# A change to a kernel

A Trainium2 kernel in raw Bass for eight cores. Each change is traced through the code before it is run; then its result is given, and at the end why.

## The inputs

From the reference program:

~~~python
D_MODEL = 1024
BATCH = 1
SEQ = 512
DEPTH = 2
CHUNK = 64
N_MEM = 256
N_MIXERS = 4
EPS = 1e-6
ROPE_THETA = 10000.0
A_EXPAND = 128
A_HEADS = D_MODEL // A_EXPAND
A_KDIM = A_EXPAND
A_VDIM = D_MODEL // A_HEADS
A_WIDTH = A_HEADS * A_KDIM
B_KERNEL = 31
B_WIDTH = D_MODEL
C_HEAD_DIM = 64
C_Q_HEADS = D_MODEL // C_HEAD_DIM
C_GROUP = 8
C_KV_HEADS = C_Q_HEADS // C_GROUP
C_WINDOW = 128
C_WINDOW_CHUNKS = C_WINDOW // CHUNK
C_Q_WIDTH = C_Q_HEADS * C_HEAD_DIM
C_KV_WIDTH = C_KV_HEADS * C_HEAD_DIM
D_HEAD_DIM = 64
D_HEADS = D_MODEL // D_HEAD_DIM
D_WIDTH = D_HEADS * D_HEAD_DIM
D_QBLOCK = 128
X_HEADS = 4
X_HEAD_DIM = 128
X_WIDTH = X_HEADS * X_HEAD_DIM
MIX_WIDTH = D_MODEL
OUT_IN = MIX_WIDTH + X_WIDTH
A_IN = 4 * A_WIDTH + X_WIDTH
B_IN = 2 * B_WIDTH + X_WIDTH
C_IN = C_Q_WIDTH + 2 * C_KV_WIDTH + X_WIDTH
D_IN = 3 * D_WIDTH + D_HEADS + X_WIDTH
FFN_HIDDEN = -(-8 * D_MODEL // (3 * 256)) * 256
kernel_name = "hybrid_interleaved_streaming_trunk"
~~~

The reference program's inputs, by name, type and shape, before any split over the cores:

~~~text
x: float32 [1, 512, 1024]
mem: float32 [1, 256, 1024]
positions: int32 [1, 512]
norm_mix_g: float32 [2, 1024]
norm_ffn_g: float32 [2, 1024]
w_out: float32 [2, 1536, 1024]
xattn_w_kv: float32 [2, 1024, 1024]
ffn_w_gu: float32 [2, 1024, 5632]
ffn_w_down: float32 [2, 2816, 1024]
mem_norm_g: float32 [1024]
final_norm_g: float32 [1024]
a_w_in: float32 [1, 1024, 4608]
a_b_in: float32 [1, 4608]
a_lb_table: float32 [3, 1024]
a_onorm_g: float32 [1, 128]
b_w_in: float32 [1, 1024, 2560]
b_b_in: float32 [1, 2560]
b_dw_w: float32 [1, 31, 1024]
b_dw_b: float32 [1, 1024]
b_ln_g: float32 [1, 1024]
b_ln_b: float32 [1, 1024]
c_w_in: float32 [0, 1024, 1792]
c_b_in: float32 [0, 1792]
c_sinks: float32 [0, 16]
d_w_in: float32 [0, 1024, 3600]
d_b_in: float32 [0, 3600]
~~~

## The kernel

This version passes the check below. Parts that the changes do not touch are left out, as marked.

~~~python
from contextlib import ExitStack
import numpy as np
import concourse.bass as bass
from concourse import mybir
F32 = mybir.dt.float32
F32R = mybir.dt.float32r
U32 = mybir.dt.uint32
ALU = mybir.AluOpType
ACT = mybir.ActivationFunctionType
AX_X = mybir.AxisListType.X
NCORES = 8
P = 128
EPS = 1e-6
S, D, M = 512, 1024, 256
OWN = S // NCORES
KT = D // P
XH = 4
XW = XH * P
MT = M // P
NH = D // P
FH = 2816
NB = FH // 256
TAPS = 31
NLB = 3
TILES = 4
PRIOR = (TILES - 1) * P
LEVELS = 8
XSCALE = float(P) ** -0.5
BLK = 512
CHUNK = 4 * BLK
STAGES = (("i", 4), ("q", 4), ("fz", 4), ("xq0", 2), ("kv0", 4), ("g", 4), ("keys1a", 1), ("out0", 6), ("keys1b", 1),
          ("gu0", 2 * NB), ("down0", NB), ("vals1", 2), ("conv", 6), ("xq1", 2), ("conv3", 2), ("out1", 6), ("gu1", 2 * NB),
          ("down1", NB))
NCH = sum(n for _, n in STAGES)
STORED = {}
for _name, _n in STAGES:
    STORED[_name] = sum(n for _, n in STAGES[:[name for name, _ in STAGES].index(_name)])
USES = [(name, n, STORED[name]) for name, n in STAGES]
USES[[name for name, _ in STAGES].index("vals1")] = ("vals1a", 1, STORED["vals1"])
USES.insert([name for name, _, _ in USES].index("out1"), ("vals1b", 1, STORED["vals1"] + 1))
_names = [name for name, _, _ in USES]
_at, _to = _names.index("conv3"), _names.index("xq1")
USES.insert(_to, USES.pop(_at))
FIRST, STORE = {}, []
# ... lines 45 to 52 stand in the diff
    RAW, (RAW + 1, RAW + 2, RAW + 3), (RAW + 4, RAW + 5), RAW + 6, RAW + 7, RAW + 8, RAW + 10)
VALUE_SLOT = RAW + 9
AT_VALUE = FIRST["xq0"]
AT_STATE = FIRST["g"] + 1
AT_OUT = FIRST["gu0"] + 3
AT_REST = FIRST["gu0"] + 9
ROWS_END = FIRST["conv"] + 2
AT_ROW0 = FIRST["conv"] + 21
AT_BIAS = FIRST["conv"] + 17
AT_MEM = FIRST["conv"] + 23
AT_ROW2 = FIRST["conv"] + 20
AT_ROW1 = FIRST["conv"] + 22
AT_KEY = FIRST["conv"] + 26
ADDED = {AT_VALUE: VALUE_SLOT, AT_STATE: MIX_SLOT, AT_STATE + 1: ROW_SLOTS[0], AT_STATE + 2: ROW_SLOTS[1], AT_OUT: ROW_SLOTS[2],
         AT_REST: REST_SLOT, AT_ROW0: ROW_SLOTS[0], AT_BIAS: BIAS_SLOT, AT_MEM: MEM_SLOTS[0], AT_MEM + 1: MEM_SLOTS[1],
         AT_ROW2: ROW_SLOTS[2], AT_ROW1: ROW_SLOTS[1], AT_KEY: KEY_SLOT}
FETCHES = list(range(NCH))
FETCHES.insert(FIRST["conv"] + 2, FETCHES.pop(FIRST["vals1b"]))
SLOT, _held = [None] * NCH, list(range(RAW))
for _n in FETCHES:
    if _n == FIRST["out1"]:
        _held.append(SLOT[FIRST["vals1b"]])
    if _n in ADDED:
        _slot = ADDED[_n]
    else:
        _slot = _held.pop(0)
        while _slot == MIX_SLOT or _slot == VALUE_SLOT and _n > FIRST["out0"] + 1 or _slot in ROW_SLOTS and ROWS_END <= _n < AT_ROW0:
            _slot = _held.pop(0)
    if _n != FIRST["vals1b"]:
        _held.append(_slot)
    SLOT[_n] = _slot
# ... lines 84 to 89 stand in the diff
COL, NCOL = {}, 0
for _name, _n in (("mix0", KT), ("mix1", KT), ("ffn0", KT), ("ffn1", KT), ("mem", KT), ("fz", NH), ("q", NH), ("xq0", XH),
                  ("xq1", XH), ("lb", NLB * NH), ("a_on", 1), ("lng", KT), ("lnb", KT), ("dwb", KT), ("dw", TAPS * KT),
                  ("valid", TILES)):
    COL[_name] = NCOL
    NCOL += _n
MAIN, MEM0, FFN0, MIX1, FFN1, FINAL = 0, 4, 6, 7, 8, 9
GAIN = ["mix0"] * TILES + ["mem"] * MT + ["ffn0", "mix1", "ffn1"]
OUT_ORDER = [4, 5, 0, 1, 2, 3]
TAP_CUT = 16
SUMS = (0, 2, 1, 3, 5, 4, 6, 7)
SUMMED = {r: i + 1 for i, r in enumerate(SUMS)}
MEAN_STEPS = ((0, 6), (6, 7), (7, 8))
def build():
    nc = bass.Bass("TRN2", target_bir_lowering=False, dynamic_dma_scratch_size=1024)
    dram = lambda name, shape, kind="ExternalInput": nc.dram_tensor(name, shape, F32, kind=kind).ap()
    weights = dram("weights", [NCH, P, CHUNK])
    xw = dram("xw", [TILES, P, D])
    mem = dram("mem", [MT, P, D])
    cst_in = dram("cst", [P, NCOL])
    rows_in = dram("rows", [1, 5 * D])
    out = dram("out", [OWN, D], "ExternalOutput")
    with ExitStack() as ctx:
        where = [nc.sbuf_base + (-nc.sbuf_base) % 64]
        def place(name, shape, dt=F32, at=None):
            size = 4
            for n in shape[1:]:
                size *= n
            if at is None:
                at = where[0]
                where[0] += size + (-size) % 32
            return nc.alloc_sbuf_tensor_at(name, shape, dt, offset=at)
        def sem(name):
            return ctx.enter_context(nc.semaphore(name))
        ident = place("ident", [P, P])
        fold = place("fold", [P, P])
        at_mask = where[0]
        mask = place("mask", [P, LEVELS - 1, P // 2])
        dw_rows = place("dw_rows", [P, KT, TAPS], at=at_mask)
        cst = place("cst_sb", [P, NCOL])
        small = place("small", [P, 160])
        at_xg = where[0]
        xg = place("xg", [P, 2, BLK])
        at_bias = where[0]
        bias_rows = place("bias_rows", [P, 2 * D])
        at_memH = where[0]
        memH = place("memH", [P, KT, M], F32R)
        at_memL = where[0]
        memL = place("memL", [P, KT, M], F32R)
        at_keys = where[0]
        keysT = place("keysT", [P, XH, M])
        vals = place("vals", [P, MT, XW])
        x = place("x", [P, D])
        at_raw = where[0]
        raw = place("raw", [P, RAW, CHUNK])
        wL = place("wL", [P, RAW, CHUNK], F32R, at=at_raw)
        wH = place("wH", [P, HI, CHUNK], F32R)
        at_hn = where[0]
        hnH = place("hnH", [P, TILES, KT, P], F32R)
        hnL = place("hnL", [P, TILES, KT, P], F32R)
        at_v = where[0]
        v = place("v", [P, TILES, D])
        at_f = where[0]
        fm = place("fm", [P, NH, P])
        at_k = where[0]
        kb = place("kb", [P, NH, P])
        at_q = where[0]
        qb = place("qb", [P, NH, P])
        at_sig = where[0]
        mrow = place("mrow", [P, MT, D])
        sig = place("sig", [P, 2, TILES * P], at=at_sig)
        at_mix = where[0]
        nkd = place("nkd", [P, 2, PRIOR], at=at_mix)
        kdT = place("kdT", [P, 2, PRIOR], at=at_mix + 3072)
        run = place("run", [P, 2, PRIOR + 8], at=at_mix + 6144)
# ... lines 165 to 189 left out
        actH = place("actH", [P, 2 * NB, P], F32R, at=at_hn)
        actL = place("actL", [P, 2 * NB, P], F32R, at=at_hn + 11 * KB)
# ... lines 192 to 206 left out
        raw_slots, lo_slots = [raw[:, i, :] for i in range(RAW)], [wL[:, i, :] for i in range(RAW)]
# ... lines 208 to 217 left out
        act1 = place("act1", [P, 2 * NB, P], F32R, at=at_hn)
# ... lines 219 to 228 left out
        n_sq, n_ms, n_root, n_scaled, n_tr, n_gain, n_hi, n_lo = (sem("n_" + n) for n in (
            "sq", "ms", "root", "scaled", "tr", "gain", "hi", "lo"))
# ... lines 231 to 241 left out
        o_acc, o_sq, o_ms, o_root, o_gated, o_tr, o_hi, o_lo = (sem("o_" + n) for n in (
            "acc", "sq", "ms", "root", "gated", "tr", "hi", "lo"))
# ... lines 244 to 246 left out
        c_glu, c_sig, c_u, c_tr, c_ub, c_prod_pool, c_prod_dve, c_prod_act, c_sum, c_done = (sem("c_" + n) for n in (
            "glu", "sig", "u", "tr", "ub", "prod_pool", "prod_dve", "prod_act", "sum", "done"))
        ln_sum, ln_cent, ln_sq, ln_part, ln_scaled, ln_var, ln_ms, ln_root, ln_norm, ln_silu, ln_hi, ln_lo = (sem("ln_" + n) for n in (
            "sum", "cent", "sq", "part", "scaled", "var", "ms", "root", "norm", "silu", "hi", "lo"))
# ... lines 251 to 258 left out
        CONV = [FIRST["conv"], FIRST["conv"] + 2, FIRST["conv"] + 4, FIRST["conv3"]]
# ... lines 260 to 301 left out
        def row_window(r, w):
            u = ub[:, r, OWN - TAPS + 1 + w.start:]
            return bass.AP(tensor=u.tensor, offset=u.offset, ap=[list(u.ap[0]), [1, OWN], [1, w.stop - w.start]])
# ... lines 305 to 307 left out
        def part(n, b):
            w = slice(b * BLK, (b + 1) * BLK)
            return wH[:, PLACE[n] % HI, w], lo_slots[SLOT[n]][:, w]
        def whole(n, b):
            return raw_slots[SLOT[n]][:, b * BLK:(b + 1) * BLK]
        def stat_tile(n, b):
            w = slice(b * P, (b + 1) * P)
            return wH[:, PLACE[n] % HI, w], lo_slots[SLOT[n]][:, w]
# ... lines 316 to 318 left out
        def _(sp):
# ... lines 320 to 353 left out
            for n in FETCHES[2:]:
# ... lines 355 to 363 left out
                if n == FIRST["down1"]:
# ... lines 365 to 371 left out
        def _(pool):
# ... lines 373 to 408 left out
            pool.wait_ge(lo_ready, PLACE[FIRST["i"] + 3] + 1)
# ... lines 410 to 420 left out
        def _(act):
            A = nc.scalar.activation
            def hi(n):
                i = PLACE[n]
                act.wait_ge(landed[SLOT[n]], 16 * HELD[n])
                if i >= HI:
                    act.wait_ge(chunk_done, SPLIT[i - HI] + 1)
                A(wH[:, i % HI, :], raw_slots[SLOT[n]], ACT.Copy).then_inc(hi_ready, 1)
            def ahead(n):
                if n in PLACE and PLACE[n] + AHEAD < len(SPLIT):
                    hi(SPLIT[PLACE[n] + AHEAD])
# ... lines 432 to 477 left out
            hi(0)
            square(1)
            root(1)
            hi(1)
# ... lines 482 to 487 left out
            hi(2)
# ... lines 489 to 520 left out
                    if h >= 2:
                        act.wait_ge(kd_done, h - 1)
                    A(sig[:, h % 2, :], ps[:, h % 2, :], ACT.Sigmoid, bias=c1("fz", h)).then_inc(z_sig, 1)
                    if h == 0:
                        query(1)
                    if h:
                        decay_copy(h - 1)
            for c in range(2):
                ahead(FIRST["xq0"] + c)
                if c == 0:
                    decay_copy(NH - 1)
            act.wait_ge(st_acc, NH)
            A(state[:, :, :], heads(2), ACT.Copy).then_inc(st_done, 1)
            act.wait_ge(chunk_done, FIRST["xq0"] + 2)
            A(xqrow[:, :], ps[:, 0, :], ACT.Copy).then_inc(xq_row, 1)
            for c in range(4):
                ahead(FIRST["kv0"] + c)
                if c == 0:
                    act.wait_ge(xq_tr, 1)
                    for h in range(XH):
                        A(xqT[:, h, :], ps[:, 1, h * P:(h + 1) * P], ACT.Identity, bias=c1("xq0", h)).then_inc(xq_done, 1)
                if c < 2:
                    keys_copy(FIRST["kv0"] + c, c, c)
                if c == 3:
                    values_copy(FIRST["kv0"] + 3)
                if c == 2:
                    softmax_exp(0, P)
            for c in range(4):
                ahead(FIRST["g"] + c)
                if c == 0:
                    act.wait_ge(pt_tr, 1)
                    A(probT[:, :, :, :], ps[:, 2:4, :], ACT.Copy).then_inc(pt_copy, 1)
                if c == 1:
                    act.wait_ge(xo_acc, 1)
                    A(mixH[:, KT:, :], ps[:, 4, :].rearrange("p (h t) -> p h t", t=P), ACT.Copy).then_inc(xo_hi, 1)
                if c == 2:
                    act.wait_ge(g_row, 1)
                    A(gate[:, 0:BLK], gate[:, 0:BLK], ACT.Silu).then_inc(g_done, 1)
                if c == 3:
                    act.wait_ge(o_acc, 1)
                    A(junk[:, :], ps[:, 2:4, :], ACT.Square).then_inc(o_sq, 1)
                    table_for(ACT.Sqrt)
                    act.wait_ge(o_ms, 1)
                    A(sm(ORT, 0, NH), sm(OMS, 0, NH), ACT.Sqrt).then_inc(o_root, 1)
            table_for(ACT.Silu)
            act.wait_ge(g_row, 2)
            A(gate[:, BLK:D], gate[:, BLK:D], ACT.Silu).then_inc(g_done, 1)
            ahead(FIRST["keys1a"])
            keys_copy(FIRST["keys1a"], 0, 5)
            for half in range(2):
                act.wait_ge(o_tr, half + 1)
                A(mixH[:, 4 * half:4 * half + 4, :], ps[:, 6 + half, :].rearrange("p (h t) -> p h t", t=P), ACT.Copy,
                  scale=c1("a_on")).then_inc(o_hi, 1)
            for c in range(5):
                ahead(FIRST["out0"] + c)
            def hidden_hi(j):
                act.wait_ge(act_tr[0], j + 1)
                A(actH[:, 2 * j:2 * j + 2, :], ps[:, 4 + j % 2, 0:256].rearrange("p (k t) -> p k t", t=P),
                  ACT.Copy).then_inc(act_hi[0], 1)
            norm_hi(FFN0)
            ahead(FIRST["keys1b"] - 1)
            ahead(FIRST["keys1b"])
            keys_copy(FIRST["keys1b"], 1, 5)
            square(FFN0)
            ahead(FIRST["gu0"])
            root(FFN0)
            act.wait_ge(n_root, FFN0 + 1)
            for j in range(NB):
                if j:
                    ahead(FIRST["gu0"] + 2 * j)
                ahead(FIRST["gu0"] + 2 * j + 1)
                act.wait_ge(chunk_done, FIRST["gu0"] + 2 * j + 2)
                if j >= 2:
                    act.wait_ge(h_done[0], j - 1)
                A(silu0[:, j % 2, :], ps[:, j % 4, 0:256], ACT.Silu, scale=sm(RT, FFN0)).then_inc(h_silu[0], 1)
# ... lines 596 to 613 stand in the diff
                A(ub[:, 2 * j:2 * j + 2, :], ps[:, 4 + j % 2, 0:256].rearrange("p (k t) -> p k t", t=P), ACT.Copy).then_inc(c_ub, 1)
            def unit_sigmoid(j):
                if j == 0:
                    table_for(ACT.Sigmoid)
                act.wait_ge(c_glu, j + 1)
                A(glu[:, j % 2, 0:256], glu[:, j % 2, 0:256], ACT.Sigmoid).then_inc(c_sig, 1)
            def conv_taps(r, to, first, last):
                act.wait_ge(c_ub, r // 2 + 1)
                for t in range(first, last):
                    ins = A(to[:, :, t], ub[:, r, OWN - TAPS + 1 + t:2 * OWN - TAPS + 1 + t], ACT.Copy, scale=c1("dw", t * KT + r))
                if last == TAPS:
                    ins.then_inc(c_prod_act, 1)
            unit_sigmoid(0)
            unit_copy(0)
            conv_taps(1, rows_act[:, 0, :, :], 0, 15)
            unit_sigmoid(1)
            conv_taps(1, rows_act[:, 0, :, :], 15, 26)
            unit_copy(1)
            conv_taps(1, rows_act[:, 0, :, :], 26, TAPS)
            conv_taps(3, rows_act[:, 1, :, :], 0, 9)
            unit_sigmoid(2)
            conv_taps(3, rows_act[:, 1, :, :], 9, 20)
            unit_copy(2)
            conv_taps(3, rows_act[:, 1, :, :], 20, TAPS)
            act.wait_ge(c_sum, SUMMED[2])
            conv_taps(4, rows_dve, 0, 4)
            unit_sigmoid(3)
            conv_taps(4, rows_dve, 4, 12)
            unit_copy(3)
            conv_taps(4, rows_dve, 12, 26)
            act.wait_ge(chunk_done, FIRST["xq1"] + 2)
            A(halves[:, 0, :], ps[:, 6, :], ACT.Copy, scale=sm(RT, MIX1)).then_inc(xq_row, 1)
            conv_taps(4, rows_dve, 26, TAPS)
            act.wait_ge(xq_tr, 2)
            for h in range(XH):
                A(xqT1[:, h, :], ps[:, 7, h * P + OWN:(h + 1) * P], ACT.Identity, bias=c1("xq1", h)).then_inc(xq_done, 1)
            table_for(ACT.Exp)
            hi(FIRST["out1"] + 2)
            softmax_exp(1, OWN)
            act.wait_ge(s_rcp, 1)
            for h in range(XH):
                ins = A(prob1[0:OWN, h, :], prob1[0:OWN, h, :], ACT.Copy, scale=small[0:OWN, ERCP + h:ERCP + h + 1])
            ins.then_inc(s_norm, 1)
            values_copy(FIRST["vals1b"])
            act.wait_ge(pt_tr, 2)
            A(probT1[:, :, :, :], ps[:, 0, :], ACT.Copy).then_inc(pt_copy, 1)
            act.wait_ge(ln_cent, 1)
            A(ysq[:, :, :], y[:, :, :], ACT.Square).then_inc(ln_sq, 1)
            table_for(ACT.Sqrt)
            act.wait_ge(xo_blank, 1)
            act.wait_ge(xo_acc, 2)
            A(xo1[:, :, 0:OWN], ps[:, 1, 0:XH * OWN].rearrange("p (h t) -> p h t", t=OWN), ACT.Copy).then_inc(xo_hi, 1)
            act.wait_ge(ln_ms, 1)
            A(yrstd[:, :], yrstd[:, :], ACT.Sqrt).then_inc(ln_root, 1)
            table_for(ACT.Silu)
            for half in range(2):
                ks = slice(4 * half, 4 * half + 4)
                act.wait_ge(ln_norm, half + 1)
                A(yn[:, ks, :], y[:, ks, :], ACT.Silu).then_inc(ln_silu, 1)
            for half in range(2):
                ks = slice(4 * half, 4 * half + 4)
                act.wait_ge(ln_silu, half + 1)
                A(mix1[:, ks, 0:OWN], yn[:, ks, :], ACT.Copy).then_inc(ln_hi, 1)
            def evacuate():
                act.wait_ge(chunk_done, FIRST["out1"] + 6)
                A(halves[:, 0, :], ps[:, 6, :], ACT.Copy).then_inc(r_out, 1)
            hi(FIRST["out1"] + 3)
            hi(FIRST["out1"] + 4)
            for c in range(2, 6):
                ahead(FIRST["out1"] + c)
            evacuate()
            table_for(ACT.Sqrt)
            norm_hi(FFN1)
            ahead(FIRST["gu1"])
            square(FFN1)
            ahead(FIRST["gu1"] + 1)
            root(FFN1)
            table_for(ACT.Silu)
            def gate_up(j):
                act.wait_ge(chunk_done, FIRST["gu1"] + 2 * j + 2)
# ... lines 694 to 705 left out
            for j in range(1, NB + 1):
                after = FIRST["gu1"] + 2 * j
# ... lines 708 to 715 left out
            for c in range(2, NB):
                ahead(FIRST["down1"] + c)
# ... lines 718 to 732 left out
        def _(dve):
# ... lines 734 to 739 left out
            def lo(n):
                i = PLACE[n]
                dve.wait_ge(hi_ready, i + 1)
                if n == FIRST["i"]:
                    dve.wait_ge(own_done, 1)
                if n == FIRST["i"] + 1:
                    dve.wait_ge(v_acc, 1)
                V.tensor_tensor(lo_slots[SLOT[n]], raw_slots[SLOT[n]], wH[:, i % HI, :].bitcast(F32), ALU.subtract).then_inc(lo_ready, 1)
            def ahead(n):
                if n in PLACE and PLACE[n] + AHEAD < len(SPLIT):
                    lo(SPLIT[PLACE[n] + AHEAD])
# ... lines 751 to 813 left out
            lo(0)
            norm_gain(1)
            mean(2)
            lo(1)
# ... lines 818 to 825 left out
            lo(2)
# ... lines 827 to 871 left out
            def level(lv):
# ... lines 873 to 876 left out
                else:
# ... lines 878 to 880 left out
                    at = sum(D >> m for m in range(1, lv - 1))
# ... lines 882 to 886 left out
                    if lv < LEVELS - 1:
                        V.tensor_tensor(Be, Be, T[:, :, 1:2].broadcast_to([P, nb, L]), ALU.mult)
                        at = sum(D >> m for m in range(1, lv))
# ... lines 890 to 896 left out
                    later = lambda t: t.rearrange("p h (n two l) -> p h n two l", two=2, l=L)[:, :, :, 1, :]
                    V.copy_predicated(later(att[:, :, :]), mask[:, lv - 1, :].rearrange("p (n l) -> p n l", l=L).bitcast(U32)
                                      .unsqueeze(1).broadcast_to([P, NH, P // (2 * L), L]),
                                      ps[:, 6 + lv % 2, :].rearrange("p (h n l) -> p h n l", h=NH, l=L)).then_inc(lv_taken, 1)
            def gate_row(half):
                dve.wait_ge(chunk_done, FIRST["g"] + 2 * half + 2)
                V.tensor_tensor(gate[:, half * BLK:(half + 1) * BLK], ps[:, half, :],
                                bias_rows[:, D + half * BLK:D + (half + 1) * BLK], ALU.add).then_inc(g_row, 1)
            def attention_out():
                dve.wait_ge(xo_hi, 1)
                V.tensor_tensor(mixL[:, KT:, :], ps[:, 4, :].rearrange("p (h t) -> p h t", t=P), mixH[:, KT:, :].bitcast(F32),
                                ALU.subtract).then_inc(xo_lo, 1)
            for c in range(2):
                ahead(FIRST["xq0"] + c)
                level(c)
            for c in range(4):
                ahead(FIRST["kv0"] + c)
                if c == 2:
                    softmax_max(0, P)
                level(2 + c)
                if c == 2:
                    softmax_norm(0, P)
            ahead(FIRST["g"])
            level(6)
            ahead(FIRST["g"] + 1)
            level(7)
            gate_row(0)
            attention_out()
            ahead(FIRST["g"] + 2)
            ahead(FIRST["g"] + 3)
            dve.wait_ge(o_sq, 1)
            link(V.reduce_sum(sm(OSS, 0, NH), junk[:, :].rearrange("p (h d) -> p h d", d=P), AX_X))
            link(V.tensor_scalar(sm(OMS, 0, NH), sm(OSS, 0, NH), 1.0 / P, EPS, ALU.mult, ALU.add))
            V.reciprocal(sm(OMS, 0, NH), sm(OMS, 0, NH)).then_inc(o_ms, 1)
            dve.wait_ge(o_root, 1)
            link(V.tensor_tensor(gated[:, :, :], heads(2), sm(ORT, 0, NH).unsqueeze(2).broadcast_to([P, NH, P]), ALU.mult))
            gate_row(1)
            dve.wait_ge(g_done, 2)
            V.tensor_tensor(gated[:, :, :], gated[:, :, :], gate[:, :].rearrange("p (h d) -> p h d", d=P),
                            ALU.mult).then_inc(o_gated, 1)
            ahead(FIRST["keys1a"])
            for half in range(2):
                dve.wait_ge(o_hi, half + 1)
                ks = slice(4 * half, 4 * half + 4)
                V.scalar_tensor_tensor(out=mixL[:, ks, :], in0=ps[:, 6 + half, :].rearrange("p (h t) -> p h t", t=P),
                                       scalar=c1("a_on"), in1=mixH[:, ks, :].bitcast(F32),
                                       op0=ALU.mult, op1=ALU.subtract).then_inc(o_lo, 1)
            for c in range(5):
                ahead(FIRST["out0"] + c)
            def renew(bank, folded=False):
                for half in range(2):
                    if folded:
                        dve.wait_ge(r_fold, half + 1)
                    w = slice(half * BLK, (half + 1) * BLK)
                    V.tensor_tensor(x[:, w], ps[:, bank + half, :], x[:, w], ALU.add).then_inc(x_new, 1)
            dve.wait_ge(chunk_done, FIRST["keys1b"])
            renew(0)
            norm_gain(FFN0)
            norm_lo(FFN0)
            ahead(FIRST["keys1b"] - 1)
            ahead(FIRST["keys1b"])
            mean(FFN0)
            def hidden_lo(j):
                dve.wait_ge(act_hi[0], j + 1)
                ks = slice(2 * j, 2 * j + 2)
                V.tensor_tensor(actL[:, ks, :], ps[:, 4 + j % 2, 0:256].rearrange("p (k t) -> p k t", t=P),
                                actH[:, ks, :].bitcast(F32), ALU.subtract).then_inc(act_lo[0], 1)
            for j in range(NB):
                ahead(FIRST["gu0"] + 2 * j)
                ahead(FIRST["gu0"] + 2 * j + 1)
                dve.wait_ge(h_silu[0], j + 1)
                if j >= 2:
                    dve.wait_ge(act_tr[0], j - 1)
                V.scalar_tensor_tensor(out=hid0[:, j % 2, :], in0=ps[:, j % 4, 256:512], scalar=sm(RT, FFN0), in1=silu0[:, j % 2, :],
                                       op0=ALU.mult, op1=ALU.mult).then_inc(h_done[0], 1)
# ... lines 972 to 990 stand in the diff
            def unit_rows(j):
                dve.wait_ge(chunk_done, CONV[j] + 2)
                if j >= 2:
                    dve.wait_ge(c_u, j - 1)
                V.scalar_tensor_tensor(out=glu[:, j % 2, :], in0=ps[:, j % 2, :], scalar=sm(RT, MIX1),
                                       in1=bias_rows[:, j * BLK:(j + 1) * BLK], op0=ALU.mult, op1=ALU.add).then_inc(c_glu, 1)
            def unit(j):
                dve.wait_ge(c_sig, j + 1)
                if j >= 2:
                    dve.wait_ge(c_tr, j - 1)
                V.scalar_tensor_tensor(out=urow[:, j % 2, :], in0=glu[:, j % 2, 256:], scalar=c1("valid"), in1=glu[:, j % 2, 0:256],
                                       op0=ALU.mult, op1=ALU.mult).then_inc(c_u, 1)
            def conv_products(r, to, w=slice(0, TAPS)):
                dve.wait_ge(c_ub, r // 2 + 1)
                dve.wait_ge(dw_turned, 1)
                V.tensor_tensor(to[:, :, w], row_window(r, w), row_weights(r, w), ALU.mult).then_inc(c_prod_dve, 1)
            def tap_sum(r, src, produced):
                dve.wait_ge(*produced)
                V.reduce_sum(y[:, r, :], src, AX_X).then_inc(c_sum, 1)
            dwb = cst[:, COL["dwb"]:COL["dwb"] + KT].unsqueeze(2).broadcast_to([P, KT, OWN])
            def add_bias(first, last):
                dve.wait_ge(c_sum, max(SUMMED[r] for r in range(first, last)))
                V.tensor_tensor(y[:, first:last, :], y[:, first:last, :], dwb[:, first:last, :], ALU.add).then_inc(c_done, 1)
            unit_rows(0)
            unit(0)
            conv_products(0, rows_dve)
            unit_rows(1)
            unit(1)
            tap_sum(0, rows_dve[:, :, :], (c_prod_dve, 1))
            dve.wait_ge(c_sum, SUMMED[0])
            conv_products(2, rows_dve)
            unit_rows(2)
            unit(2)
            tap_sum(2, rows_dve[:, :, :], (c_prod_dve, 2))
            tap_sum(1, rows_act[:, 0, :, :], (c_prod_act, 1))
            unit_rows(3)
            unit(3)
            tap_sum(3, rows_act[:, 1, :, :], (c_prod_act, 2))
            dve.wait_ge(c_sum, SUMMED[1])
            conv_products(6, rows_act[:, 0, :, :])
            tap_sum(5, rows_pool[:, :, :], (c_prod_pool, 1))
            tap_sum(4, rows_dve[:, :, :], (c_prod_act, 3))
            add_bias(0, 6)
            softmax_max(1, OWN)
            tap_sum(6, rows_act[:, 0, :, :], (c_prod_dve, 3))
            add_bias(6, 7)
            dve.wait_ge(s_exp, 2 * XH)
            V.reciprocal(small[0:OWN, ERCP:ERCP + XH], small[0:OWN, ESUM:ESUM + XH]).then_inc(s_rcp, 1)
            tap_sum(7, rows_act[:, 1, :, :], (c_prod_pool, 2))
            add_bias(7, 8)
            columns_of = lambda name: cst[:, COL[name]:COL[name] + KT].unsqueeze(2).broadcast_to([P, KT, OWN])
            wide = lambda t: t.unsqueeze(1).broadcast_to([P, KT, OWN])
            dve.wait_ge(ln_sum, 1)
            V.tensor_tensor(y[:, :, :], y[:, :, :], wide(ps[:, 4, 0:OWN]), ALU.subtract).then_inc(ln_cent, 1)
            dve.wait_ge(ln_sq, 1)
            V.reduce_sum(ypart[:, :], ysq[:, :, :].rearrange("p k t -> p t k"), AX_X).then_inc(ln_part, 1)
            V.tensor_tensor(y[:, :, :], y[:, :, :], columns_of("lng"), ALU.mult).then_inc(ln_scaled, 1)
            dve.wait_ge(ln_var, 1)
            link(V.tensor_scalar(yrstd[:, :], ps[:, 4, OWN:P], EPS, None, ALU.add))
            V.reciprocal(yrstd[:, :], yrstd[:, :]).then_inc(ln_ms, 1)
            dve.wait_ge(ln_scaled, 1)
            dve.wait_ge(ln_root, 1)
            for half in range(2):
                ks = slice(4 * half, 4 * half + 4)
                link(V.tensor_tensor(y[:, ks, :], y[:, ks, :], wide(yrstd[:, :])[:, ks, :], ALU.mult))
                V.tensor_tensor(y[:, ks, :], y[:, ks, :], columns_of("lnb")[:, ks, :], ALU.add).then_inc(ln_norm, 1)
            lo(FIRST["out1"] + 2)
            for half in range(2):
                ks = slice(4 * half, 4 * half + 4)
                dve.wait_ge(ln_hi, half + 1)
                V.tensor_tensor(mix1[:, ks, OWN:P], yn[:, ks, :], mix1[:, ks, 0:OWN].bitcast(F32), ALU.subtract).then_inc(ln_lo, 1)
            def evacuate():
                dve.wait_ge(chunk_done, FIRST["out1"] + 6)
                V.tensor_copy(halves[:, 1, :], ps[:, 7, :]).then_inc(r_out_dve, 1)
            lo(FIRST["out1"] + 3)
            lo(FIRST["out1"] + 4)
            for c in range(2, 4):
                ahead(FIRST["out1"] + c)
# ... lines 1069 to 1072 left out
            ahead(FIRST["gu1"] - 2)
            ahead(FIRST["gu1"] - 1)
# ... lines 1075 to 1090 left out
            ahead(FIRST["gu1"])
            ahead(FIRST["gu1"] + 1)
            for j in range(1, NB + 1):
                after = FIRST["gu1"] + 2 * j
# ... lines 1095 to 1100 left out
            hidden_lo1(NB - 1)
            for c in range(2, NB):
                ahead(FIRST["down1"] + c)
# ... lines 1104 to 1118 left out
        def _(pe):
            mm = nc.tensor.matmul
            def ready(n, b=0):
                if b == 0:
                    pe.wait_ge(lo_ready, PLACE[n] + 1)
# ... lines 1124 to 1175 left out
            def prior_rows(t):
                wide = lambda k: part(FIRST["i"] + k // 4, k % 4)
                for k in range(KT):
                    if k % 4 == 0:
                        pe.wait_ge(n_hi, 2 * t + k // 4 + 1)
                        pe.wait_ge(hi_ready, PLACE[FIRST["i"] + k // 4] + 1)
                    mm(ps[:, t, :], hnH[:, t, k, :], wide(k)[0], start=(k == 0), stop=False)
                for k in range(KT):
                    if k % 4 == 0:
                        pe.wait_ge(lo_ready, PLACE[FIRST["i"] + k // 4] + 1)
# ... lines 1186 to 1347 left out
            for h in range(NH):
                to = heads(2)[:, h, :]
                mm(to, att[:, h, :], v[:, v_at(0), h * P:(h + 1) * P], start=True, stop=False)
                ins = mm(to, qb[:, h, :], state[:, h, :], start=False, stop=True)
            ins.then_inc(o_acc, 1)
            main_rows(FIRST["g"] + 3, 3, 1, main)
            def gated_turn():
                pe.wait_ge(o_gated, 1)
                for half in range(2):
                    for h in range(4):
                        ins = nc.tensor.transpose(ps[:, 6 + half, h * P:(h + 1) * P], gated[:, 4 * half + h, :], ident[:, :])
                    ins.then_inc(o_tr, 1)
            def pairs(n, pair, bank, product, a, first, last):
                for kk in range(2):
                    for b in range(2):
                        ready(n, 2 * kk + b)
                        ins = product(ps[:, bank + b, :], a(2 * pair + kk), part(n, 2 * kk + b), first and kk == 0, last and kk == 1)
                ins.then_inc(chunk_done, 1)
            keys(FIRST["keys1a"], 5)
            gated_turn()
            pe.wait_ge(xo_lo, 1)
            pe.wait_ge(g_row, 2)
            for c, pair in enumerate(OUT_ORDER):
                if c == 2:
                    pe.wait_ge(o_lo, 2)
                pairs(FIRST["out0"] + c, pair, 0, exact, lambda k: (mixH[:, k, :], mixL[:, k, :]), c == 0, c == 5)
            def hidden_turn(j):
                pe.wait_ge(h_done[0], j + 1)
                if j == 1:
                    pe.wait_ge(kv_k, 4)
                if j >= 2:
                    pe.wait_ge(act_lo[0], j - 1)
                for k in range(2):
                    ins = nc.tensor.transpose(ps[:, 4 + j % 2, k * P:(k + 1) * P], hid0[:, j % 2, k * P:(k + 1) * P], ident[:, :])
                ins.then_inc(act_tr[0], 1)
            pe.wait_ge(kv_k, 3)
            head_keys(FIRST["keys1b"], 0, 5)
            turn(FFN0)
            head_keys(FIRST["keys1b"], 1, 5).then_inc(chunk_done, 1)
            pe.wait_ge(n_lo, 2 * FFN0 + 2)
            for j in range(NB):
                if j >= 4:
                    pe.wait_ge(h_done[0], j - 3)
                for c in range(2):
                    main_rows(FIRST["gu0"] + 2 * j + c, c, j % 4, (lambda k: hfH[:, k, :], lambda k: hfL[:, k, :]))
                if j:
                    hidden_turn(j - 1)
            for c in range(NB):
                pe.wait_ge(act_lo[0], c + 1)
                pairs(FIRST["down0"] + c, c, 6, exact, lambda k: (actH[:, k, :], actL[:, k, :]), c == 0, c == NB - 1)
                if c == 2:
                    hidden_turn(NB - 1)
            def unit_turn(j):
                pe.wait_ge(c_u, j + 1)
                if j >= 2:
                    pe.wait_ge(c_ub, j - 1)
                for k in range(2):
                    ins = nc.tensor.transpose(ps[:, 4 + j % 2, k * P:(k + 1) * P], urow[:, j % 2, k * P:(k + 1) * P], ident[:, :])
                ins.then_inc(c_tr, 1)
            pe.wait_ge(consts, 3)
            values(FIRST["vals1a"], 0, 0, 2)
            turn(MIX1)
            values(FIRST["vals1a"], 0, 2, 4)
            pe.wait_ge(n_gain, 2 * MIX1 + 2)
            def whole_rows(n, c, bank, first=0, last=4):
                pe.wait_ge(landed[SLOT[n]], 16 * HELD[n])
                for kk in range(first, last):
                    k = 4 * c + kk
                    ins = mm(ps[:, bank, :], hn1[:, k, :], whole(n, kk), start=(k == 0), stop=(k == KT - 1))
                if last == 4:
                    ins.then_inc(chunk_done, 1)
            def split_rows(n, c, bank):
                pe.wait_ge(unit_lo, c + 1)
                for kk in range(4):
                    ready(n, kk)
# ... lines 1423 to 1435 stand in the diff
            whole_rows(CONV[3], 0, 1)
            unit_turn(2)
            whole_rows(CONV[3] + 1, 1, 1)
            whole_rows(FIRST["xq1"], 0, 6)
            unit_turn(3)
            whole_rows(FIRST["xq1"] + 1, 1, 6)
            values(FIRST["vals1b"], 1, 0, 1)
            pe.wait_ge(xq_row, 2)
            for h in range(XH):
                ins = nc.tensor.transpose(ps[:, 7, h * P:(h + 1) * P], halves[:, 0, h * P:(h + 1) * P], ident[:, :])
            ins.then_inc(xq_tr, 1)
            values(FIRST["vals1b"], 1, 1, 2)
            scores(1, xqT1, OWN)
            values(FIRST["vals1b"], 1, 2, 4)
            def half_width(n, c, bank, a):
                for kk in range(4):
                    ready(n, kk)
                    k = 4 * (c % 2) + kk
                    ins = both(ps[:, bank, :], a(k), part(n, kk), k == 0, k == KT - 1)
                ins.then_inc(chunk_done, 1)
            def half_unsplit(n, c, bank, a):
                pe.wait_ge(landed[SLOT[n]], 16 * HELD[n])
                for kk in range(4):
                    ins = mm(ps[:, bank, :], a(4 * c + kk), whole(n, kk), start=False, stop=(kk == 3))
                ins.then_inc(chunk_done, 1)
            def pair_unsplit(n, pair, bank, a):
                pe.wait_ge(landed[SLOT[n]], 16 * HELD[n])
                for kk in range(2):
                    for b in range(2):
                        ins = mm(ps[:, bank + b, :], a(2 * pair + kk), whole(n, 2 * kk + b), start=False, stop=False)
                ins.then_inc(chunk_done, 1)
            def fold_turn(bank, rows):
                for k in range(4):
                    ins = mm(ps[:, bank, k * OWN:(k + 1) * OWN], rows[:, k * P:(k + 1) * P], fold[:, OWN:P], start=True, stop=True)
                return ins
            own_turned = lambda k: ps[:, 2 + 3 * (k // 4), (k % 4) * OWN:(k % 4 + 1) * OWN]
            def own_turn(half):
                for k in range(4 * half, 4 * half + 4):
                    mm(own_turned(k), x[:, k * P:(k + 1) * P], ident[:, OWN:P], start=(k % 4 == 0), stop=False)
            def channel_mean(bank, t, first, last):
                for r in range(first, last):
                    ins = mm(ps[:, bank, 0:OWN], sm(INV_D).broadcast_to([P, P]), t[:, r, :], start=(r == 0), stop=(r == KT - 1))
                return ins
            def fold_rows():
                for b in range(2):
                    pe.wait_ge((r_out, r_out_dve)[b], 1)
                    mm(ps[:, 6 + b, :], fold[:, :], halves[:, b, :], start=True, stop=True).then_inc(r_fold, 1)
            def mixed(c):
                pairs(FIRST["out1"] + c, OUT_ORDER[c], 6, both, lambda k: mix1[:, k, :], False, c == 5)
            def attended(c):
                n = FIRST["out1"] + c
                pe.wait_ge(landed[SLOT[n]], 16 * HELD[n])
                for kk in range(2):
                    for b in range(2):
                        ins = mm(ps[:, 6 + b, :], xo1[:, 2 * c + kk, :], whole(n, 2 * kk + b), start=(c == 0 and kk == 0), stop=False)
                ins.then_inc(chunk_done, 1)
            pe.wait_ge(c_ub, 4)
            own_turn(1)
            for i, (first, last) in enumerate(MEAN_STEPS):
                pe.wait_ge(c_done, i + 1)
                ins = channel_mean(4, y, first, last)
                if i == 0:
                    for j in range(KEEP_UP):
                        mm(ps[:, 1, 0:256], ident[:, :], x[:, 0:256], start=True, stop=True)
                    pe.wait_ge(s_norm, 2)
                    for t in range(MT):
                        for h in range(XH):
                            at = (t * XH + h) * OWN
                            turned_prob = nc.tensor.transpose(ps[:, 0, at:at + OWN], prob1[0:OWN, h, t * P:(t + 1) * P], ident[0:OWN, 0:OWN])
                    turned_prob.then_inc(pt_tr, 1)
            ins.then_inc(ln_sum, 1)
            pe.wait_ge(kv_v, 2)
            own_turn(0)
            pe.wait_ge(pt_copy, 2)
            for h in range(XH):
# ... lines 1511 to 1537 left out
            for j in range(NB):
                if j >= 4:
                    pe.wait_ge(r_gu, j - 3)
                for c in range(2):
                    n = FIRST["gu1"] + 2 * j + c
                    if n in PLACE:
# ... lines 1544 to 1553 left out
            def spread_gain():
                pe.wait_ge(in_fin, 16)
                pe.wait_ge(h_done[1], NB - 1)
# ... lines 1557 to 1561 left out
            for c in range(NB - 1):
                pe.wait_ge(act_lo[1], c + 1)
                if FIRST["down1"] + c in PLACE:
                    pairs(FIRST["down1"] + c, c, 6, both, lambda k: act1[:, k, :], c == 0, False)
                else:
                    pair_unsplit(FIRST["down1"] + c, c, 6, lambda k: act1[:, k, :].bitcast(F32))
                if c == 0:
                    hidden_fold(NB - 1)
                if c == 2:
                    spread_gain()
            pe.wait_ge(act_lo[1], NB)
            for b in range(2):
                for kk in range(2):
                    ready(NCH - 1, 2 * kk + b)
                    ins = both(ps[:, 6 + b, :], act1[:, 2 * (NB - 1) + kk, :], part(NCH - 1, 2 * kk + b), False, kk == 1)
# ... lines 1577 to 1595 left out
def kernel(**inputs):
# ... lines 1597 to 1601 left out
    chunks = {
        "q": by_rows(aw[:, 0:D]), "fz": by_heads(aw[:, D:2 * D]), "i": by_rows(aw[:, 2 * D:3 * D]),
        "g": by_rows(aw[:, 3 * D:4 * D]), "xq0": by_rows(aw[:, 4 * D:]),
        "conv": by_rows(beside(bw[:, D:2 * D], bw[:, 0:D])), "xq1": by_rows(bw[:, 2 * D:]),
# ... lines 1606 to 1611 left out
    kv1, conv = chunks["kv1"], chunks["conv"]
    chunks.update(keys1a=kv1[0:1], keys1b=kv1[1:2], vals1=kv1[2:4], conv=conv[0:6], conv3=conv[6:8])
    weights = np.ascontiguousarray(np.concatenate([chunks[name] for name, _ in STAGES]))
    vectors = {
        "mix0": a["norm_mix_g"][0], "mix1": a["norm_mix_g"][1], "ffn0": a["norm_ffn_g"][0], "ffn1": a["norm_ffn_g"][1],
        "mem": a["mem_norm_g"], "fz": ab[D:2 * D], "q": ab[0:D], "xq0": ab[4 * D:], "xq1": bb[2 * D:], "lb": a["a_lb_table"],
# ... lines 1618 to 1634 left out
    r = run_bass_kernel_spmd(nc, per_core, core_ids=list(range(NCORES)))
    return np.concatenate([r.results[core]["out"] for core in range(NCORES)])[None]
~~~

## The check

Each version is built for the chip and then run in the instruction-level simulator with its race detector on. The run must end, and the outputs must be finite and agree with the reference within bounds. A version can fail by a data race, a semaphore race, a deadlock, NaN or inf, wrong values, a read of memory that it has not written, or a refusal by the build. The simulator fills memory that was never written with NaN and refuses most reads of bytes that still belong to an earlier tile.

## Change 1, to the kernel above

~~~diff
--- before.py
+++ after.py
@@ -45,8 +45,8 @@
 for _name, _n, _at in USES:
     FIRST[_name] = len(STORE)
     STORE += range(_at, _at + _n)
-RAW, HI = 8, 4
-WHOLE = [FIRST["conv"]] + list(range(FIRST["conv"] + 3, FIRST["xq1"] + 2)) + [FIRST["out1"], FIRST["out1"] + 1, FIRST["gu1"] + 1, FIRST["down1"] + 3]
+RAW, HI = 6, 6
+WHOLE = list(range(FIRST["conv"] + 5, FIRST["xq1"] + 2)) + [FIRST["out1"], FIRST["out1"] + 1, FIRST["gu1"] + 1, FIRST["down1"] + 3]
 SPLIT = [n for n in range(NCH) if n not in WHOLE]
 PLACE = {n: i for i, n in enumerate(SPLIT)}
 MIX_SLOT, ROW_SLOTS, MEM_SLOTS, REST_SLOT, BIAS_SLOT, KEY_SLOT, NSLOT = (
@@ -84,6 +84,9 @@
 BEFORE = [max([m for m in range(n) if SLOT[m] == SLOT[n]], default=None) for n in range(NCH)]
 HELD = [sum(SLOT[m] == SLOT[n] for m in range(n + 1)) for n in range(NCH)]
 AHEAD = 3
+FURTHER = (4, 6, 8)
+DOWN_SPLITS = [[SPLIT[PLACE[FIRST["down0"]] + AHEAD + i] for i in range(c + sum(e < c for e in FURTHER), c + 1 + sum(e <= c for e in FURTHER))]
+               for c in range(NB - 2)]
 WARM_UP = 11
 KEEP_WARM = 7
 KEEP_UP = 2
@@ -596,18 +599,19 @@
                 if j:
                     hidden_hi(j - 1)
             for c in range(NB - 2):
-                ahead(FIRST["down0"] + c)
+                for n in DOWN_SPLITS[c]:
+                    hi(n)
                 if c == 2:
                     hidden_hi(NB - 1)
             table_for(ACT.Sqrt)
-            hi(FIRST["conv"] + 1)
+            hi(FIRST["conv"] + 3)
             square(MIX1)
             for half in range(2):
                 ks = slice(4 * half, 4 * half + 4)
                 act.wait_ge(n_gain, 2 * MIX1 + half + 1)
                 A(hn1H[:, ks, :], hn1[:, ks, :], ACT.Copy).then_inc(unit_hi, 1)
             root(MIX1)
-            hi(FIRST["conv"] + 2)
+            hi(FIRST["conv"] + 4)
             hi(FIRST["vals1b"])
             def unit_copy(j):
                 act.wait_ge(c_tr, j + 1)
@@ -972,19 +976,20 @@
                 if j:
                     hidden_lo(j - 1)
             for c in range(NB - 2):
-                ahead(FIRST["down0"] + c)
+                for n in DOWN_SPLITS[c]:
+                    lo(n)
                 if c == 2:
                     hidden_lo(NB - 1)
             dve.wait_ge(chunk_done, FIRST["vals1a"])
             renew(6)
-            lo(FIRST["conv"] + 1)
+            lo(FIRST["conv"] + 3)
             norm_gain(MIX1)
             mean(MIX1)
             for half in range(2):
                 ks = slice(4 * half, 4 * half + 4)
                 dve.wait_ge(unit_hi, half + 1)
                 V.tensor_tensor(hn1L[:, ks, :], hn1[:, ks, :], hn1H[:, ks, :].bitcast(F32), ALU.subtract).then_inc(unit_lo, 1)
-            lo(FIRST["conv"] + 2)
+            lo(FIRST["conv"] + 4)
             lo(FIRST["vals1b"])
             dve.wait_ge(in_rows1, 16)
             dve.wait_ge(n_root, MIX1 + 1)
@@ -1423,13 +1428,13 @@
                     k = 4 * c + kk
                     ins = exact(ps[:, bank, :], (hn1H[:, k, :], hn1L[:, k, :]), part(n, kk), k == 0, k == KT - 1)
                 ins.then_inc(chunk_done, 1)
-            whole_rows(CONV[0], 0, 0)
+            split_rows(CONV[0], 0, 0)
             split_rows(CONV[0] + 1, 1, 0)
             split_rows(CONV[1], 0, 1)
             unit_turn(0)
-            whole_rows(CONV[1] + 1, 1, 1)
+            split_rows(CONV[1] + 1, 1, 1)
             pe.wait_ge(c_glu, 1)
-            whole_rows(CONV[2], 0, 0)
+            split_rows(CONV[2], 0, 0)
             unit_turn(1)
             whole_rows(CONV[2] + 1, 1, 0)
             pe.wait_ge(c_glu, 2)
~~~

### Trace

1. The diff, in order.
 - `RAW, HI` go from 8, 4 to 6, 6. This resizes `raw`, `wL` and `wH` and renumbers slots, `landed` and the `wH` rotation.
 - `WHOLE` loses the conv chunks before `conv+5`.
 - `DOWN_SPLITS` is new.
 - ACT and DVE each run a `DOWN_SPLITS` loop during down0, then `hi`/`lo` of `conv+3` and `conv+4` in place of `conv+1` and `conv+2`.
 - PE turns three `whole_rows` calls into `split_rows`, on banks 0 and 1.

2. Chunk numbers. `FIRST`: i 0, q 4, fz 8, xq0 12, kv0 14, g 18, keys1a 22, out0 23, keys1b 29, gu0 30, down0 52, vals1a 63, conv 64, conv3 70, xq1 72, vals1b 74, out1 75, gu1 81, down1 103. NCH is 114. The new `WHOLE` is 69..73, 75, 76, 82, 106. So `SPLIT` is 0..68, 74, 77, 78, 79, 80, 81, 83 and so on, with PLACE[68]=68, PLACE[74]=69, PLACE[77]=70.

3. Does every split chunk get exactly one `hi` and one `lo`, in PLACE order? The base is PLACE[52]+3 = 55.
 - c=0..3 give 55, 56, 57, 58.
 - c=4 has `range(4, 6)`: 59, 60. c=5 has `range(6, 7)`: 61.
 - c=6 has `range(7, 9)`: 62, 63. c=7 has `range(9, 10)`: 64.
 - c=8 has `range(10, 12)`: 65, 66.

 Explicit calls then cover 67, 68 and 74, and later 77, 78, 79. `ahead(77)` gives SPLIT[73]=80, `ahead(78)` gives 81, `ahead(79)` gives 83. There is no gap or duplicate. The last `ahead` in gu0 is at 51 and gives 54, which joins onto 55. `hi_ready` and `lo_ready` therefore still equal PLACE+1.

4. Does PE agree on which chunks are whole? `split_rows` takes 64, 65, 66, 67, 68 and `whole_rows` takes 69, 70, 71, 72, 73. That matches `WHOLE`. The K half is argument c: 64 with c=0, 65 with 1, 66 with 0, 67 with 1, 68 with 0, 69 with 1. Bank 0 starts at k=0 and continues from chunk 64 into 65, and again from 68 into 69. Bank 1 takes 66 then 67. `pe.wait_ge(c_glu, 1)` still stands before 68 restarts bank 0, so the DVE read in `unit_rows(0)` has finished.

5. Space. A chunk is 2048 × 4 = 8192 bytes. (8+4) and (6+6) are both 98304 bytes, so `at_hn` and everything placed after it stay where they were. The start of `wH` moves down by 16384 bytes. Both names are computed from `where[0]`.

6. Slots by hand. Extras are MIX 6, ROW 7, 8, 9, MEM 10, 11, REST 12, BIAS 13, KEY 14 and VALUE 15, sixteen in all.
 - Chunks 0..11 use 0..5 twice. 12 takes 15; 13..18 take 0..5; 19, 20, 21 take 6, 7, 8; 22 takes 15.
 - 23..28 take 0..5; 29→7, 30→8, 31→0 after dropping 15; 33→9; 39→12.
 - From there ten slots rotate: 56→4, 57→5, 58→7, 59→12, 60→8, 61→0, 62→1, 63→9, 64→2, 65→3.
 - Then 74→4, 66→5, 67→12, 68→0, 69→1, 70→2, 71→3, 72→5, 73→12.
 - 75→0, 76→1, 77→2, 78→3, 79→5, 80→12, 81→13, 82→4.

 Is slot 4 reused while 74 holds it? It comes back to `_held` only at 75 and is next given to 82. So index order matches fetch order for that slot, and HELD and BEFORE are right.

7. Row slots before the convolution writes rows. Their last tenants are 58, 60 and 63. `unit_rows(0)` waits for `chunk_done` 66, ahead of every row product, so the tenants are gone.

8. Deadlock on fetches? A raw slot is refilled at the tightest 6 chunks later. Fetch 6 has BEFORE 0 and needs `chunk_done` 1, while the old `hi(6)` already needed SPLIT[2]+1 = 3. No printed `hi` therefore waits on more than before in that stretch. Later: 74 has BEFORE 56, 66 has 57, 67 has 59, 68 has 61. SP fetches 64, 65, 74, 66, 67, 68, all released by down0 chunks. Other loads interleaved in SP are left out.

9. Deadlock on `wH`? `hi(65)` waits for 60 and `hi(66)` for 61, while PE needs only `act_lo` and splits already issued. `hidden_hi(10)` runs at c=2, after `hi(57)`, which waits for 52. `hi(67)` waits for 62. DVE reaches `lo(67)` after `chunk_done` 63, and PE finishes down0 without chunk 67. `hi(68)` waits for 63. `hi(74)` has i=69 and waits for SPLIT[63]+1 = 64, the end of vals1a. PE reaches that before the conv chunks, and it needs no later ACT sigmoid. `lo(68)` and `lo(74)` precede `unit_rows(0)`, and their `hi` calls precede `unit_sigmoid(0)`. No cycle forms.

10. Out1 tail: `hi(83)` has i=75, waits for SPLIT[69]+1 = 75, and its slot 0 was held by 75, so the fetch waits for 76. Chunk 75 is `attended(0)`, fed by `xo_hi`, which ACT issued earlier. `hi(84)` waits for 78; chunk 77 needs `lo(77)` and `ln_lo`, both earlier on DVE. This closes.

11. Overwrites in `wH`. Row i%6 is rewritten after `chunk_done` passes SPLIT[i-6]. That increment sits on a PE matmul behind `lo_ready`, so the DVE read of the same row is covered too. The Trainium skill says matmuls start and complete in program order, so the last one covers its group. `hi(4)` and `hi(5)` now wait only for landing; they write rows 4 and 5, which have no earlier tenant under that name.

12. Readers that move: `hn1H` and `hn1L` were last read by chunk 66 and are now read by 67 and 68. The written halves are covered by `unit_lo`, and `hn1` is waited for through `n_gain`. Does a later writer share their bytes? `glu` and `urow` can be written once 66 chunks are done, but `ub` and the row products come after `unit_turn(0)`, hence after chunk 66, and could now overlap chunks 67 and 68. The placements of `hn1H`, `hn1L`, `ub` and the rows are in left-out lines, so no collision is shown.

13. VALUE_SLOT's second tenant is now chunk 22, inside the code's own bound of `out0+1`. Its region is left out. New moving operands are all `part` views in F32R, as in the other split calls.

14. Forecast: coverage, slot order, banks and waits all close. The riskiest new access is the read of `hn1H` and `hn1L` in chunks 67 and 68. Its data is ordered by `pe.wait_ge(unit_lo, c + 1)`, but its later neighbours in memory are unseen. A race there is the residual risk; the printed lines point to a pass.

Verdict before the run: it passes the check (chance of passing: 71 in 100).

### Result

The version passed the check.

## Why change 1 passed

A near version deadlocked:

~~~text
DeadlockException: Deadlock detected!
simulate(): machine quiescent with 5 timeline(s) still parked — deadlock:
  Core 0: DVE waits for ACT, ACT waits for DVE.
  Core 0: DVE is stuck at I-1747 (EventSemaphore, just before kernel.py:750): hi_ready (Sem116) is 67 and must be >= 68. ACT I-874 (Activation, kernel.py:430) would add 1, but comes 8 instructions after I-866, where ACT is stuck; 36 more instructions would add to it.
  Core 0: ACT is stuck at I-866 (EventSemaphore, just before kernel.py:611): n_gain (Sem137) is 14 and must be >= 15. DVE I-1750 (TensorTensor, kernel.py:771) would add 1, but comes 3 instructions after I-1747, where DVE is stuck; 3 more instructions would add to it.
[cut]
~~~

From that version to this one:

~~~diff
--- before.py
+++ after.py
@@ -85,5 +85,6 @@
 HELD = [sum(SLOT[m] == SLOT[n] for m in range(n + 1)) for n in range(NCH)]
 AHEAD = 3
-DOWN_SPLITS = [[SPLIT[PLACE[FIRST["down0"]] + AHEAD + i] for i in range(c + max(0, c - 4) // 2, c + 1 + max(0, c - 3) // 2)]
+FURTHER = (4, 6, 8)
+DOWN_SPLITS = [[SPLIT[PLACE[FIRST["down0"]] + AHEAD + i] for i in range(c + sum(e < c for e in FURTHER), c + 1 + sum(e <= c for e in FURTHER))]
                for c in range(NB - 2)]
 WARM_UP = 11
~~~

The riskiest place is the chain of splits through `down0`. Both ACT and DVE must split every chunk of `SPLIT` once and in order, because `lo` waits for `hi_ready` to reach `PLACE[n] + 1`. With `PLACE[FIRST["down0"]] + AHEAD` = 55, the explicit calls resume at chunk 67. The nine trips must therefore issue chunks 55 to 66, which is twelve splits.

`FURTHER = (4, 6, 8)` gives one extra split in each of trips 4, 6 and 8. The offsets run without a gap: 0, 1, 2, 3, then 4–5, 6, 7–8, 9, 10–11.

The near version's `c + max(0, c - 4) // 2` to `c + 1 + max(0, c - 3) // 2` gives extras only in trips 5 and 7. That is eleven splits, ending at chunk 65, so chunk 66 is never split before `hi(FIRST["conv"] + 3)`. After that call `hi_ready` is 66 + 1 = 67, while `lo(67)` needs 68, exactly as the message says.

DVE stops before `norm_gain(MIX1)`, which leaves `n_gain` at 14. ACT needs 15 for `hn1H`, and its next `hi` lies behind that wait. The rule comes from the code, and the message confirms it.

The trace in hindsight. The forecast was right. Step 3 decided it: twelve splits, 55 to 66, continue at 67, 68 and 74, so the counts equal `PLACE` + 1. The slot table of step 6, the waits of steps 8 to 10 and the bytes of step 5 all recount correctly.

Steps 12 and 13 rested on placements in left-out lines. Step 8 also left open the loads that SP interleaves. The pass settles these doubts for the simulator: no race on `hn1H` or `hn1L` during chunks 67 and 68, and none on the value slot. Chip behaviour was not run.

To carry over. When a change spreads split-ahead calls over a loop by a formula, expand every trip and check that the list joins, without gap or duplicate, the chunk before the loop and the first explicit call after it. A count one short stalls a consumer that waits for place plus one.
